# A change to a kernel

A Trainium2 kernel in raw Bass. Each change is traced through the code before it is run; then its result is given, and at the end why.

## The inputs

From the reference program:

~~~python
D_MODEL = 1024
BATCH = 1
SEQ = 256
DEPTH = 1
EPS = 1e-6
GRID_W = 64
D_MIX = D_MODEL
GLA_HEADS = 4
GLA_DK = 64
GLA_DV = 128
GLA_KEY_WIDTH = GLA_HEADS * GLA_DK
GLA_WIDTH = GLA_HEADS * GLA_DV
GLA_GATE_RANK = 16
GLA_GATE_NORM = 16.0
GLA_CHUNK = 64
ATT_HEADS = 8
ATT_KV_HEADS = 2
ATT_HEAD_DIM = 64
ATT_WIDTH = ATT_HEADS * ATT_HEAD_DIM
ATT_KV_WIDTH = ATT_KV_HEADS * ATT_HEAD_DIM
Q_BLOCK = 128
ROPE_THETA = 10000.0
N_GROUPS = 8
EXPERTS_PER_GROUP = 8
N_EXPERTS = N_GROUPS * EXPERTS_PER_GROUP
TOP_K = 2
D_EXPERT = 512
MOE_BLOCK = 128
IN_SIZES = (GLA_KEY_WIDTH, GLA_KEY_WIDTH, GLA_WIDTH, GLA_WIDTH,
            GLA_GATE_RANK, GLA_GATE_RANK,
            ATT_WIDTH, ATT_KV_WIDTH, ATT_KV_WIDTH)
D_IN = 2336
N_MEM = 256
NORM_EPS = 1e-6
NEG_INF = -1e30
MIX_WIDTH = D_MODEL
MOBA_WIDTH = MIX_WIDTH // 2
RET_WIDTH = MIX_WIDTH - MOBA_WIDTH
MOBA_HEAD_DIM = 64
MOBA_HEADS = MOBA_WIDTH // MOBA_HEAD_DIM
MOBA_BLOCK = 256
MOBA_TOPK = 3
MOBA_Q_BLOCK = 32
def setup_inputs(seed=0):
    out = dict(first_inputs(seed))
    for name, value in second_inputs(seed + 1).items():
        if name != "x":
            out[name + "_2"] = value
    return out
def setup_inputs(seed=0):
    import zlib
    import numpy as np
    out = dict(_drawn_inputs(seed))
    spreads = {}
    factors = {'gla_up_fwd_bias': 2.936,
     'gla_out_gain': 3.78,
     'q_norm_gain': 2.859,
     'k_norm_gain': 2.768,
     'b_group': 4.863,
     'b_expert': 5.897,
     'att_out_gain': 4.025,
     'norm2_gain': 2.816}
    for name, (base, spread) in spreads.items():
        noise = np.random.default_rng([zlib.crc32(name.encode()), seed]).standard_normal(out[name].shape)
        drawn = base * np.exp(spread * noise) if base else spread * noise
        out[name] = __import__('jax').numpy.asarray(drawn.astype(out[name].dtype))
    for name, factor in factors.items():
        out[name] = (out[name] * factor).astype(out[name].dtype)
    return out
~~~

## The kernel

This version passes the check below. Parts that the changes do not touch are left out, as marked.

~~~python
from contextlib import ExitStack
import numpy as np
import concourse.bass as bass
from concourse import mybir
F32 = mybir.dt.float32
I32 = mybir.dt.int32
ALU = mybir.AluOpType
ACT = mybir.ActivationFunctionType
AX = mybir.AxisListType
P = 128
SEQ, D = 256, 1024
TT = SEQ // P
KD = D // P
EPS = 1e-6
GLA_H, GLA_DK, GLA_DV, GLA_CHUNK, GLA_RANK = 4, 64, 128, 64, 16
GATE_NORM = 16.0
GQA_H, GQA_KV, HD = 8, 2, 64
NG, EPG, NE, F_EXP = 8, 8, 64, 512
# ... lines 19 to 24 left out
POST_SLOTS = (2, 3, 4, 5, 0)
# ... lines 26 to 37 left out
RING, SLOT = 6, 4096
TOK = 32
BATCH = 4
# ... lines 41 to 47 left out
FAR = 4096.0
GQA_PAIRS = [(0, 2), (1, 3), (4, 6), (5, 7)]
MOE_UNITS = [(part, q) for q in range(BATCH) for part in ("gate", "up", "down")]
assert len(MOE_UNITS) == 2 * RING
def shape_constants():
# ... lines 53 to 56 left out
    half = GLA_CHUNK // 2
# ... lines 58 to 61 left out
    cols = {
# ... lines 63 to 65 left out
        "ones": np.ones((P, P)),
        "rank8": np.tile(NG - np.arange(NG), (P, 1)),
        "slot": np.tile(np.arange(TOK), (P, 1)),
        "rounds": np.tile(TOK * np.arange(1, MAX_ROUNDS), (P, 1)),
# ... lines 70 to 83 left out
    at, n = {}, 0
    for name, a in cols.items():
        at[name] = (n, n + a.shape[1])
# ... lines 87 to 107 left out
    c2 = np.concatenate([np.asarray(a, f) for a in cols2.values()], 1)
    mask = np.concatenate([fwd, fwd, bwd, bwd], 1).astype(np.int32)
    return c1, at, c2, at2, mask
def build(nc, t_in, consts, out):
    c1_at, c2_at = consts["c1_at"], consts["c2_at"]
    with ExitStack() as ctx:
# ... lines 114 to 119 stand in the diff
                ("n", "mix mix2 pc pf"),
                ("tp", "n1 mm mix n2 pm mix2 pc pf"),
                ("Ta", "n1 mm mix n2 pm mix2 pc cmix pf"),
                ("Tv", "n1 mm mix n2 pm mix2 pc cmix pf")):
            base = 0
            for group in stages.split():
# ... lines 126 to 132 stand in the diff
            for stage, n in zip("in out in2 out2 cq co".split(), counts):
                if (stage, signal) != ("out", "ev0"):
                    counted[f"{stage}_{signal}"] = ("all_" + signal, base, 1)
                    base += n
        for signal in ("sc", "nm", "exp", "scaled", "ptp", "PT", "pv"):
            for stage, base in (("gqa", 0), ("moba", 8), ("cross", 14)):
                counted[f"{stage}_{signal}"] = ("attention_" + signal, base, 1)
        for signal, name in (("gs_mm", "sc"), ("gs_tp", "ptp"), ("gs_act", "exp"), ("gs_dve", "PT")):
            counted[signal] = ("attention_" + name, 22, 1)
        for signal, base in (("gu_mm", 0), ("down_mm", 4), ("down_fin", 8)):
            counted[signal] = ("ffn_mm", base, 1)
        counted["k_tp"], counted["att_sq"] = ("att_sum", TT, 1), ("gqa_sq", TT, 1)
        def gs_at(stage, i):
            last = GU_SEVEN - 1
            if stage in ("p1", "silu11", "p7", "p5", "silu384"):
                return at("gs_act", 5 * i + 1 + ("p1", "silu11", "p7", "p5", "silu384").index(stage))
# ... lines 149 to 155 stand in the diff
            if name not in sems:
                sems[name] = ctx.enter_context(nc.semaphore(name))
            return sems[name]
        def at(name, value):
            _, base, stride = counted.get(name, (name, 0, 1))
            return S(name), base + stride * value
        ring = sb("ring", RING * SLOT)
        x = sb("x", TT * D).rearrange("p (t d) -> p t d", t=TT)
        xn = sb("xn", TT * D).rearrange("p (t d) -> p t d", t=TT)
        xT_ = sb("xT", KD * SEQ)
        xT = xT_.rearrange("p (k s) -> p k s", k=KD)
# ... lines 167 to 174 left out
        col_gain = sb("col_gain", 7 * KD).rearrange("p (r k) -> p r k", r=7)
        moe_gain = sb("moe_gain", KD)[:, :]
# ... lines 177 to 179 left out
        def C1(name, lo=0, hi=None):
            a, b = c1_at[name]
            return c1[:, a + lo:(b if hi is None else a + hi)]
# ... lines 183 to 185 left out
        ident = C1("ident")
        bank = [ctx.enter_context(nc.psum_tensor(f"bank{i}", [P, 512], F32)) for i in range(8)]
# ... lines 188 to 190 left out
        def slot(g):
# ... lines 192 to 235 left out
        rt = [temp(128).rearrange("p (t e) -> p t e", t=TT) for _ in range(3)]
        r8 = [temp(16).rearrange("p (t e) -> p t e", t=TT) for _ in range(6)]
        rg = [temp(16).rearrange("p (t e) -> p t e", t=TT) for _ in range(4)]
        rs = [temp(TT) for _ in range(12)]
        picked = cut(2 * NE).rearrange("p (t e) -> p t e", t=TT)
        gate_of = cut(2 * NE).rearrange("p (t e) -> p t e", t=TT)
        place = cut(TT * (NE + BATCH)).rearrange("p (t e) -> p t e", t=TT)
        slots_now = cut(TOK)
        rounds_f = cut(8)
        sel = cut(2 * P).rearrange("p (t s) -> p t s", t=TT)
        sel_gate = cut(2 * P).rearrange("p (t s) -> p t s", t=TT)
        sel_gateT = cut(2 * P)
        xg = cut(KD * P).rearrange("p (k s) -> p k s", k=KD)
# ... lines 249 to 352 left out
        def product_bank(name, u, t):
            return 2 + u - 2 * t if name == "co" else (2 * u + t) % 4
# ... lines 355 to 360 left out
        def _(sp):
# ... lines 362 to 376 left out
            def moe_load(u, expert):
                part, _ = MOE_UNITS[u]
                w = t_in["w_" + part][0, expert].rearrange("e (p k) c -> p (e k c)", p=P)
                sp.dma_start(slot(PRE_UNITS + u), w).then_inc(S(f"moe_in{u % RING}"), 16)
# ... lines 381 to 385 left out
            def moe_slot_free(u, done):
                part, q = MOE_UNITS[u - RING]
                n = done + q + 1 if u >= RING else done - BATCH + q + 1
                sp.wait_ge(*at({"gate": "moe_g", "up": "moe_gu", "down": "moe_d"}[part], n))
# ... lines 390 to 392 left out
            def resident(dst, k, n, c, signal):
                sp.dma_start(dst.rearrange("p (k c) -> p k c", k=n), rows[:, k:k + n, c:c + D]).then_inc(S(signal), 16)
# ... lines 395 to 414 left out
            sp.wait_ge(*at("n2_n", TT))
            resident(xT_[:, :], 4, 2, D, "cvw_in")
            resident(mix_[:, :], 6, 2, D, "cvw_in")
            sp.wait_ge(*at("picked", TT))
# ... lines 419 to 442 left out
            for u, (src, view, signal, value) in enumerate(post):
                if u < POST_RING:
                    part, q = MOE_UNITS[RING + (POST_SLOTS[u] - G2) % RING]
                    sp.wait_ge(S("moe_d" if part == "down" else "moe_gu"), rounds * NE + (q + 2 - BATCH))
# ... lines 447 to 461 left out
        def _(pool):
# ... lines 463 to 478 left out
            def rstd(name, n, width, col, ready):
                pool.wait_ge(*at(f"{name}_ss", ready))
                pool.tensor_scalar(stat[:, col:col + n], stat[:, col:col + n], 1.0 / width, EPS, ALU.mult,
                                   ALU.add).then_inc(S("pool_chain"), 1)
# ... lines 483 to 505 left out
                rstd_tile("att", t, 2, 512)
# ... lines 507 to 513 left out
                rstd_tile("n2", t, 4)
            pool.wait_ge(*at("gate_sum", 1))
            pool.tensor_tensor(r8[4], r8[1], rs[5].unsqueeze(2).to_broadcast([P, TT, EPG]), ALU.mult).then_inc(S("pool_chain"), 1)
            pool_chain[0] += 1
            pool.wait_ge(*at("pool_chain", pool_chain[0]))
            pool.tensor_tensor(gate_of.rearrange("p t (g e) -> p t g e", g=NG), rg[2].unsqueeze(3).to_broadcast([P, TT, NG, EPG]),
                               r8[4].unsqueeze(2).to_broadcast([P, TT, NG, EPG]), ALU.mult).then_inc(S("gates"), 1)
# ... lines 521 to 544 left out
            pool.tensor_tensor(stat[:, 117:118], stat[:, 114:115], stat[:, 115:116], ALU.add).then_inc(S("pool_chain"), 1)
            pool.wait_ge(*at("pool_chain", pool_chain[0] + 1))
            pool.tensor_scalar(stat[:, 117:118], stat[:, 117:118], 1.0, EPS, ALU.mult, ALU.add).then_inc(S("pool_chain"), 1)
            pool.wait_ge(*at("pool_chain", pool_chain[0] + 2))
            pool.wait_ge(*at("last_ss", 3))
            pool.tensor_tensor(stat[:, 116:117], stat[:, 116:117], stat[:, 117:118], ALU.add).then_inc(S("pool_chain"), 1)
            pool.wait_ge(*at("pool_chain", pool_chain[0] + 3))
            pool.tensor_tensor(stat[:, 57:58], stat[:, 116:117], C1("neghalf", 0, 1), ALU.pow).then_inc(S("of_rstd"), 1)
        @block.tensor
        def _(pe):
            def transposes(name, src, t, b0=None):
                if b0 is None:
                    pe.wait_ge(*at(f"{name}_n", t + 1))
                    b0 = 4 + 2 * t
                for k in range(KD):
                    i = pe.transpose(bank[b0 + k // 4][:, (k % 4) * P:(k % 4 + 1) * P],
                                     src[:, t, k * P:(k + 1) * P], ident)
                i.then_inc(S(f"{name}_tp"), 1)
            def keep_clock(n, free):
                for _ in range(n):
                    pe.matmul(bank[free][:, 0:P], xn[:, 0, 0:P], xn[:, 0, 0:P], start=True, stop=True)
            def wait_T(name, t):
                pe.wait_ge(*at(f"{name}_Ta", t + 1))
                pe.wait_ge(*at(f"{name}_Tv", t + 1))
# ... lines 569 to 657 left out
            for t in range(TT):
                pe.wait_ge(*at(f"x_in{t}", 16))
                transposes("n1", x, t, 4 + 2 * t)
                if t == 0:
                    pe.wait_ge(*at("firstgain_in", 16))
                    pe.transpose(bank[3][:, 0:KD], gain_rows[0:KD, :], ident[0:KD, 0:KD]).then_inc(S("colgain_tp"), 1)
# ... lines 664 to 670 left out
            pe.transpose(bank[7][:, 0:7 * KD + 4], gain_rows, ident[0:7 * KD + 4, 0:7 * KD + 4]).then_inc(S("colgain_tp"), 1)
# ... lines 672 to 722 left out
            for t in range(TT):
                for r in range(2):
                    i = pe.transpose(bank[4][:, r * SEQ + t * P:r * SEQ + (t + 1) * P],
                                     kdup[:, t, r, :, :].rearrange("p u d -> p (u d)"), ident)
# ... lines 727 to 740 left out
            def gqa_turn(n):
# ... lines 742 to 744 left out
                for c in range(4):
                    i = pe.transpose(bank[4][:, c * P:(c + 1) * P], probs[:, n % 2, c * P:(c + 1) * P], ident)
# ... lines 747 to 760 left out
            def att_sums(t):
# ... lines 762 to 766 left out
                pe.matmul(bank[3][:, t:t + 1], att_fold[t], C1("ones", 0, 1), start=True, stop=True).then_inc(S("att_sum"), 1)
            def gla_transposes(t):
                pe.wait_ge(*at("mix_n", t + 1))
                if t == 0:
                    pe.wait_ge(*at("gla_sq", 4))
                else:
                    pe.wait_ge(*at("att_o", 2))
                for k in range(4):
                    i = pe.transpose(bank[6 - 2 * t + k // 2][:, (k % 2) * P:(k % 2 + 1) * P], mix[:, t, k * P:(k + 1) * P], ident)
                i.then_inc(S("mix_tp"), 1)
            def out_part(u, t, part):
                w = slot(OUT_G[u]).rearrange("p (k c) -> p k c", k=KD)
                pe.wait_ge(*at(f"w1_in{OUT_G[u] % RING}", 32))
                if part == "att":
                    pe.wait_ge(*at("att_o", t + 1))
                else:
                    wait_T("mix", t)
                for k in (range(4, KD) if part == "att" else range(4)):
                    a = att_oT[t][:, k - 4, :] if part == "att" else xT[:, k, t * P:(t + 1) * P]
                    i = pe.matmul(bank[product_bank("out", u, t)][:, :], a, w[:, k, :], start=(k == 4), stop=(k == 3))
                if part == "gla":
                    i.then_inc(S("out_mm"), 1)
            def gla_scores(r):
                pe.wait_ge(*at("gla_qk", 3 + r))
                for odd in range(2):
                    if r == 0:
                        pe.wait_ge(*at("rest_exp", odd + 1))
                    else:
                        pe.wait_ge(*at("gla_masked", odd + 1))
# ... lines 796 to 822 left out
            def gla_out(t):
# ... lines 824 to 826 left out
                for r in range(2):
# ... lines 828 to 834 left out
                    for di, ch in parts:
                        cc = 64 * (ch % 2)
                        n = ch - 1 if di == 0 else 2 - ch
                        for odd in range(2):
                            o = 64 * odd
                            i = pe.matmul(bank[6 + odd][cc:cc + 64, r * P:(r + 1) * P],
                                          decay_exp[o:o + 64, 2 * di + r, t, 1, cc:cc + 64],
                                          state[o:o + 64, 2 * di + r, n, :], start=False, stop=True,
                                          skip_group_check=True)
# ... lines 844 to 866 left out
            out_part(0, 0, "att")
            att_sums(1)
            gla_transposes(0)
            out_part(1, 0, "att")
            out_part(0, 0, "gla")
            gla_transposes(1)
            out_part(1, 0, "gla")
            out_part(0, 1, "att")
# ... lines 875 to 884 stand in the diff
                    i = pe.matmul(bank[t][:, 0:72], xT[:, k, t * P:(t + 1) * P], w_route[:, k, :], start=(k == 0),
# ... lines 886 to 906 stand in the diff
                    for t in range(TT):
# ... lines 908 to 915 stand in the diff
                it = c * NB + b
                def arrive(part, q):
                    u = MOE_UNITS.index((part, q))
                    pe.wait_ge(*at(f"moe_in{u % RING}", it * 32 + 16 * (u // RING + 1)))
                def hidden(part, q, dst, signal):
                    arrive(part, q)
                    w = slot(PRE_UNITS + MOE_UNITS.index((part, q))).rearrange("p (k c) -> p k c", k=KD)
                    for k in range(KD):
                        if (part, q, k) == ("gate", 0, 4):
                            pe.wait_ge(*at("moe_xg_v", it + 1))
                        for j in range(4):
                            i = pe.matmul(dst[TOK * j:TOK * (j + 1), 0:P], xg[:, k, TOK * q:TOK * (q + 1)],
                                          w[:, k, j * P:(j + 1) * P], start=(k == 0), stop=(k == KD - 1),
                                          tile_position=(0, TOK * j))
                    i.then_inc(S(signal), 1)
# ... lines 931 to 941 left out
                def down(q):
                    arrive("down", q)
                    w = slot(PRE_UNITS + MOE_UNITS.index(("down", q))).rearrange("p (k c) -> p k c", k=4)
                    pe.wait_ge(*at("moe_hT", it * BATCH + q + 1))
                    if q >= 2:
                        pe.wait_ge(*at("moe_y_a", it * (2 * BATCH) + 2 * q - 2))
                        pe.wait_ge(*at("moe_y_v", it * (2 * BATCH) + 2 * q - 2))
                    for k in range(4):
                        if (q, k) == (BATCH - 1, 2):
                            pe.wait_ge(*at("moe_half", it * 16 + 16))
                        for m in range(4):
                            i = pe.matmul(bank[6 + q % 2][TOK * m:TOK * (m + 1), 0:SEQ],
                                          hT[:, q % 2, TOK * k:TOK * (k + 1)], w[:, k, SEQ * m:SEQ * (m + 1)],
                                          start=(k == 0), stop=(k == 3), tile_position=(0, TOK * m))
                    i.then_inc(S("moe_d"), 1)
                pe.wait_ge(*at("moe_xg_a", it + 1))
                for q in range(BATCH):
                    if q < 2:
                        pe.wait_ge(*at("moe_xadd", it * 4 + 1 + q))
                    hidden("gate", q, bank[q % 2], "moe_g")
# ... lines 962 to 980 left out
                for n in range(4):
                    t, half = n // 2, n % 2
                    if n < 2:
                        pe.wait_ge(*at("moe_y_a", it * (2 * BATCH) + 2 * BATCH - 1 + half))
                        pe.wait_ge(*at("moe_y_v", it * (2 * BATCH) + 2 * BATCH - 1 + half))
# ... lines 986 to 1189 left out
            def gate_up_products(i):
                (b11, b12, b21, b22), (t1, t2, t4) = gate_up_parts(i)
                s1, s2, s3, s4 = gs_S
                def block_product(m, left, right, first):
                    for k in range(4):
                        j = pe.matmul(gate_up_bank(i, m), left[:, k, :], right[:, k, :, :], start=(first and k == 0), stop=(k == 3),
                                      skip_group_check=not first)
# ... lines 1197 to 1247 left out
            for part in range(2):
                down_product(4, "P4", part, part + 1)
                down_product(5, "P4", part, part + 1).then_inc(S("down_fin"), 1)
        @block.scalar
        def _(act):
            A = nc.scalar.activation
            act_chain = [0]
            def link(i):
                i.then_inc(S("act_chain"), 1)
                act_chain[0] += 1
                act.wait_ge(*at("act_chain", act_chain[0]))
# ... lines 1259 to 1265 left out
            def evac_T(name, gain=None, dst=xT, tiles=range(TT), b0=(4, 6)):
                for t in tiles:
                    act.wait_ge(*at(f"{name}_tp", t + 1))
                    src = bank[b0[t]]
                    if gain is None:
                        i = A(dst[:, 0:4, t * P:(t + 1) * P], src[:, :].rearrange("p (k s) -> p k s", k=4), ACT.Copy)
                    else:
                        for k in range(4):
                            i = A(dst[:, k, t * P:(t + 1) * P], src[:, k * P:(k + 1) * P], ACT.Copy,
                                  scale=col_gain[:, gain, k:k + 1])
                    i.then_inc(S(f"{name}_Ta"), 1)
# ... lines 1277 to 1290 left out
            def in_evac(u):
                c, n = IN_UNITS[u]
                act.wait_ge(*at("in_mm", 2 * u + 1))
                A(proj[:, 0, c:c + n], bank[0][:, 0:n], ACT.Copy, scale=stat[:, 0:1]).then_inc(S("in_ev0"), 1)
# ... lines 1295 to 1313 left out
            for i4 in range(4):
# ... lines 1315 to 1317 left out
                A(key_exp[:, i4, :, :], b.rearrange("p (t w c) -> p t w c", t=TT, w=2)[:, :, 0, :], ACT.Exp,
                  scale=-1.0 / GATE_NORM).then_inc(S("sum_exp"), 1)
            for di in range(2):
                act.wait_ge(*at("rest_mm", di + 1))
                A(key_rest[:, di, :, :].rearrange("p t c -> p (t c)"), bank[6 + di][:, :], ACT.Exp,
                  scale=1.0 / GATE_NORM).then_inc(S("rest_exp"), 1)
            act.wait_ge(*at("gqk_tp", 1))
            A(gqT[:, :, :].rearrange("p r s -> p (r s)"), bank[5][:, :], ACT.Copy, scale=GLA_DK ** -0.5
              ).then_inc(S("gqkT"), 1)
            act.wait_ge(*at("gqa_tp", 1))
            for r in range(2):
                A(gqa_qT[:, 2 * r:2 * r + 2, :].rearrange("p r s -> p (r s)"), bank[2 + r][:, :], ACT.Copy,
                  scale=HD ** -0.5).then_inc(S("gqa_T"), 1)
# ... lines 1331 to 1339 left out
            def gla_copies(t):
                act.wait_ge(*at("gla_o", t + 1))
                for odd in range(2):
                    src = bank[6 + odd][:, 0:2 * P].rearrange("p (r d) -> p r d", r=2)
                    for dst, f, name in ((o_gla[:, t, :], ACT.Copy, "gla_oc"), (gate_tmp[:, 1, t, :], ACT.Square, "gla_sq")):
# ... lines 1345 to 1348 left out
            def mix_evac(t):
                act.wait_ge(*at("mix_tp", t + 1))
                A(xT[:, 0:2, t * P:(t + 1) * P], bank[6 - 2 * t][:, 0:2 * P].rearrange("p (k s) -> p k s", k=2), ACT.Copy
# ... lines 1352 to 1361 left out
            gqa_exp(6)
            gla_copies(0)
            gqa_exp(7)
            silu_gate(0)
            gla_copies(1)
            silu_gate(1)
# ... lines 1368 to 1377 stand in the diff
            act.wait_ge(*at("route_d", 1))
            A(rg[1], rg[0], ACT.Exp).then_inc(S("route_e"), 1)
            act.wait_ge(*at("route_d", 2))
            A(r8[4], r8[2], ACT.Exp).then_inc(S("route_e"), 1)
            act.wait_ge(*at("moegain_in", 16))
            def gathered(it):
                act.wait_ge(*at("moe_xg_mm", it * 2 + 1))
# ... lines 1385 to 1391 stand in the diff
                it = c * NB + b
                act.wait_ge(*at("moe_selT_tp", it + 1))
                A(sel_gateT, bank[5][:, 0:SEQ], ACT.Copy).then_inc(S("moe_selT"), 1)
                for q in range(BATCH):
                    rows_at = bass.ds(b * CV_COLS, CV_COLS)
                    homes = [(moe_v[:, :, rows_at], kept_v), (moe_k[:, :, rows_at], kept_k)]
                    homes = [(home, kept.rearrange("p (t c) -> p t c", t=TT)) for home, kept in homes]
                    if q == 2:
                        act.wait_ge(*at("cvw_in", 48))
                        act.wait_ge(*at("ckw_in", 96))
                        for home, kept in homes:
                            A(kept, home, ACT.Copy)
                    act.wait_ge(*at("moe_g", it * BATCH + q + 1))
                    A(eg[:, q % 2, :], bank[q % 2][:, 0:P], ACT.Silu).then_inc(S("moe_e"), 1)
                    if q == BATCH - 1:
                        act.wait_ge(*at("moe_gu", it * BATCH + BATCH))
                        gathered(it + 1)
                    act.wait_ge(*at("moe_d", it * BATCH + q + 1))
                    for m in (0, 2):
                        A(y_batch[TOK * q:TOK * (q + 1), SEQ * m:SEQ * (m + 1)],
                          bank[6 + q % 2][TOK * m:TOK * (m + 1), 0:SEQ], ACT.Copy).then_inc(S("moe_y_a"), 1)
                    if q == BATCH - 1:
                        for home, kept in homes:
                            i = A(home, kept, ACT.Copy)
                        i.then_inc(S("moe_v_ev"), 1)
            for t in range(TT):
                act.wait_ge(S("moe_xadd"), rounds * (4 * NB) + 2 + 2 * t)
                square("fin", x, 6, mix, t)
                evac_T("pm", 1, tiles=(t,))
            def evac_even(name, n, dst_of, bank_of, scale=1.0):
                for u in range(n):
                    act.wait_ge(*at(f"{name}_mm", 2 * u + 1))
                    A(dst_of(u), bank_of(u), ACT.Copy, scale=scale).then_inc(S(f"{name}_ev0"), 1)
# ... lines 1425 to 1427 left out
            def in2_evac(u):
# ... lines 1429 to 1431 left out
                A(proj2[:, 0, IN2_UNITS[u]:IN2_UNITS[u] + 512], bank[0][:, :], ACT.Copy, scale=in2_scale[:, 0:1]).then_inc(S("in2_ev0"), 1)
# ... lines 1433 to 1447 left out
            for r in range(2):
                act.wait_ge(*at("m_tp", r + 1))
                A(two_chunks(m_qT, r), bank[2 + r][:, :], ACT.Copy, scale=HD ** -0.5).then_inc(S("m_T"), 1)
# ... lines 1451 to 1458 left out
            A(two_chunks(r_qT, 0), bank[6][:, :], ACT.Copy).then_inc(S("r_T"), 1)
            in2_evac(5)
            for t in range(TT):
                act.wait_ge(*at("ret_o", t + 1))
                A(r_square[:, t, :], bank[6 + t][:, :], ACT.Square).then_inc(S("ret_sq"), 1)
                A(ret_o[:, t, :], bank[6 + t][:, :], ACT.Copy).then_inc(S("ret_oc"), 1)
# ... lines 1465 to 1473 left out
            def y_half(name, t):
                for u in range(2):
                    act.wait_ge(*at(f"{name}_mm", 2 * u + t + 1 if name == "down" else 2 * t + u + 1))
                    A(y[:, t, 512 * u:512 * (u + 1)], bank_y(name, u, t)[:, :], ACT.Copy).then_inc(S(f"{name}_ev{t}"), 1)
# ... lines 1478 to 1512 left out
            def gate_up_turned(i):
                j = 2 * (GU_FIRST + i)
                act.wait_ge(*at("gs_tp", i + 1))
                A(ffT[:, j:j + 2, :].rearrange("p k s -> p (k s)"), bank[7][:, :], ACT.Copy).then_inc(S("ff_h"), 2)
            act.wait_ge(*at("ff_h", 4))
            for i in range(GU_SEVEN):
# ... lines 1519 to 1522 left out
                A(p1, gate_up_bank(i, 0), ACT.Copy).then_inc(S("gs_act"), 1)
# ... lines 1524 to 1528 left out
                A(p7, gate_up_bank(i, 2), ACT.Copy).then_inc(S("gs_act"), 1)
# ... lines 1530 to 1532 left out
                A(p5, gate_up_bank(i, 3), ACT.Copy).then_inc(S("gs_act"), 1)
# ... lines 1534 to 1536 left out
            A(down_p1, DOWN_BANK["P1"][:, :], ACT.Copy).then_inc(S("down_p1"), 1)
            y_square("down", "of", 56, 0)
            for n, c in enumerate(LAST_PARTS):
                act.wait_ge(*at("down_ev1", n + 1))
                A(xn[:, 1, c], y[:, 1, c], ACT.Square, scale=D ** -0.5, accum_out=stat[:, 114 + n:115 + n]).then_inc(S("last_ss"), 1)
        @block.vector
        def _(dve):
            V = nc.vector
            dve_chain = [0]
            V.memset(xn[:, 0, 0:P], 0.0).then_inc(S("clock_in"), 1)
            def link(i):
                i.then_inc(S("dve_chain"), 1)
                dve_chain[0] += 1
                dve.wait_ge(*at("dve_chain", dve_chain[0]))
            def scaled(name, src, col, gain=None, dst=xn, signal=None, tiles=range(TT)):
                for t in tiles:
# ... lines 1553 to 1558 left out
                    i.then_inc(S(signal or f"{name}_n"), 1)
            def evac_T(name, gain=None, dst=xT, tiles=range(TT), b0=(4, 6)):
                for t in tiles:
                    dve.wait_ge(*at(f"{name}_tp", t + 1))
                    src = bank[b0[t] + 1]
                    if gain is None:
                        i = V.tensor_copy(dst[:, 4:8, t * P:(t + 1) * P], src[:, :].rearrange("p (k s) -> p k s", k=4))
                    else:
                        i = V.tensor_tensor(dst[:, 4:8, t * P:(t + 1) * P], src[:, :].rearrange("p (k s) -> p k s", k=4),
                                            col_gain[:, gain, 4:8].unsqueeze(2).to_broadcast([P, 4, P]), ALU.mult)
                    i.then_inc(S(f"{name}_Tv"), 1)
            dve.wait_ge(*at("colgain_tp", 1))
            V.tensor_copy(col_gain[:, 0, :], bank[3][:, 0:KD]).then_inc(S("colgain"), 1)
# ... lines 1572 to 1586 left out
            V.tensor_tensor(col_gain[:, 1, :], col_gain[:, 1, :], col_gain[:, 6, :], ALU.mult).then_inc(S("colgain"), 1)
# ... lines 1588 to 1600 left out
            for t in range(TT):
                dve.wait_ge(*at("gate_ln", t + 1))
                V.scalar_tensor_tensor(la[:, t, :], bank[6 + t][:, :], 0.0, gate_tmp[:, 0, t, :], ALU.min,
                                       ALU.subtract).then_inc(S("la"), 1)
# ... lines 1605 to 1669 left out
            def att_gained(t):
                dve.wait_ge(*at("att_sq", t + 1))
                V.tensor_tensor(att_oT[t], bank[5][:, :].rearrange("p (k s) -> p k s", k=4),
                                att_col.unsqueeze(2).to_broadcast([P, 4, P]), ALU.mult).then_inc(S("att_o"), 1)
            def att_fold_squares(t):
# ... lines 1675 to 1677 left out
                V.tensor_tensor(q[:, 0, :], q[:, 0, :], q[:, 1, :], ALU.add).then_inc(S("att_folded"), 1)
# ... lines 1679 to 1685 left out
            def gla_squares_sum(t):
                dve.wait_ge(*at("gla_sq", 2 * (t + 1)))
                V.tensor_reduce(stat[:, 8 + 4 * t:12 + 4 * t], gate_tmp[:, 1, t, :].rearrange("p (h d) -> p h d", h=GLA_H),
                                AX.X, ALU.add).then_inc(S("gla_ss"), 1)
# ... lines 1690 to 1758 left out
            mix_evac(1)
            def add_out(name, t, u):
                xs = x[:, t, 512 * u:512 * (u + 1)]
                dve.wait_ge(*at(f"{name}_mm", 2 * t + u + 1))
                V.scalar_tensor_tensor(xs, bank[(2 * u + t) % 4][:, :], stat[:, 2 + t:3 + t], xs, ALU.mult, ALU.add
                                       ).then_inc(S(f"{name}_ev{t}"), 1)
# ... lines 1765 to 1773 stand in the diff
            V.memset(stat[:, 123:124], 0.0).then_inc(S("moe_d"), 1)
# ... lines 1775 to 1785 stand in the diff
                ranked, group, most = rg[3][:, t, :], rg[2][:, t, :], rs[11][:, t:t + 1]
                own_group = rt[0][:, t, :].rearrange("p (g e) -> p g e", g=NG)
# ... lines 1788 to 1793 stand in the diff
                link(V.tensor_reduce(r8[0][:, t, :], own_group.rearrange("p g e -> p e g"), AX.X, ALU.add))
                above, below = (rt[n][:, t, :].rearrange("p (i j) -> p i j", i=EPG) for n in (1, 2))
                other = r8[0][:, t, :].unsqueeze(1).to_broadcast([P, EPG, EPG])
                own = r8[0][:, t, :].unsqueeze(2).to_broadcast([P, EPG, EPG])
                V.tensor_tensor(above, other, own, ALU.is_gt)
                link(V.tensor_tensor(below, other, own, ALU.is_ge))
                link(V.copy_predicated(rt[1][:, t, :], C1("lower", 0, NE).bitcast(I32), rt[2][:, t, :]))
                link(V.tensor_reduce(r8[3][:, t, :], above, AX.X, ALU.add))
# ... lines 1802 to 1832 stand in the diff
            link(V.tensor_tensor(r8[1], r8[4], r8[5], ALU.mult))
# ... lines 1834 to 1846 stand in the diff
                    it = c * NB + b
                    dve.wait_ge(*at("moe_sel", it + 1))
                    for t in range(TT):
                        i = V.tensor_tensor(
                            sel_gate[:, t, :].rearrange("p (q j) -> p q j", q=BATCH),
                            sel[:, t, :].rearrange("p (q j) -> p q j", q=BATCH),
                            gate_of[:, t, bass.ds(b * BATCH, BATCH)].unsqueeze(2).to_broadcast([P, BATCH, TOK]),
                            ALU.mult)
                    i.then_inc(S("moe_selg"), 1)
                    dve.wait_ge(*at("moe_xg_mm", it * 2 + 2))
                    dve.wait_ge(*at("moe_selg", it + 1))
                    select(bass.ds(b * BATCH + BATCH, BATCH))
                    for q in range(BATCH):
                        dve.wait_ge(*at("moe_e", it * BATCH + q + 1))
                        dve.wait_ge(*at("moe_gu", it * BATCH + q + 1))
# ... lines 1862 to 1865 left out
                        dve.wait_ge(*at("moe_h", it * BATCH + q + 1))
                        V.transpose(hT[:, q % 2, :], hx[:, q % 2, :, :].rearrange("p j f -> p (j f)")
                                    ).then_inc(S("moe_hT"), 1)
                        if q == BATCH - 1:
                            gathered(it + 1)
                        dve.wait_ge(*at("moe_d", it * BATCH + q + 1))
                        for m in (1, 3):
                            V.tensor_copy(y_batch[TOK * q:TOK * (q + 1), SEQ * m:SEQ * (m + 1)],
                                          bank[6 + q % 2][TOK * m:TOK * (m + 1), 0:SEQ]).then_inc(S("moe_y_v"), 1)
                        if q == 2:
                            for n, kept in enumerate((kept_v, kept_k)):
                                V.copy_predicated(kept, first_round.bitcast(I32), bank[4][:, n * P:(n + 1) * P])
                    for n in range(4):
                        t, half = n // 2, n % 2
                        xs = x[:, t, half * 512:(half + 1) * 512]
                        dve.wait_ge(*at("moe_cmb", it * 4 + n + 1))
# ... lines 1882 to 1888 stand in the diff
            def evac_odd(name, n, dst_of, bank_of, scale=None):
                for u in range(n):
                    dve.wait_ge(*at(f"{name}_mm", 2 * u + 2))
                    if scale is None:
                        i = V.tensor_copy(dst_of(u), bank_of(u))
                    else:
                        i = V.tensor_scalar(dst_of(u), bank_of(u), scale, None, ALU.mult)
# ... lines 1896 to 1898 left out
            evac_T("pm", 1)
# ... lines 1900 to 1907 left out
            def rope(c0, nh, hw, name):
                v = proj2[:, :, c0:c0 + nh * HD].rearrange("p t (h d) -> p t h d", d=HD)
                lo, hi = v[:, :, :, 0:hw], v[:, :, :, hw:2 * hw]
                cos, sin = (C2(f"{name}_{f}").rearrange("p (t d) -> p t d", t=TT).unsqueeze(2)
                            .to_broadcast([P, TT, nh, hw]) for f in ("cos", "sin"))
# ... lines 1913 to 1916 left out
                link(V.tensor_tensor(lo, tmp[0], tmp[1], ALU.subtract))
                V.tensor_tensor(hi, tmp[2], tmp[3], ALU.add).then_inc(S("rope"), 1)
            def moba_max(n):
# ... lines 1920 to 1925 left out
                link(V.tensor_tensor(p, bank[2 + n % 2][:, :].rearrange("p (j s) -> p j s", s=w),
                                     C2("causal", 2 * P - w, 2 * P).unsqueeze(1).to_broadcast([P, len(heads), w]), ALU.add))
                V.tensor_reduce(negmax[:, c:c + 2 * len(heads) - 1:2], p, AX.X, ALU.max, negate=True
                                ).then_inc(S("moba_nm"), 1)
            def moba_scale(n):
                t, heads = MOBA_GROUPS[n]
                w, c = (t + 1) * P, MOBA_H * t + heads[0]
                c = slice(c, c + 2 * len(heads) - 1, 2)
# ... lines 1934 to 1997 left out
            for t in range(TT):
                dve.wait_ge(*at("ret_sq", t + 1))
                V.tensor_reduce(stat[:, 40 + RET_H * t:40 + RET_H * (t + 1)],
                                r_square[:, t, :].rearrange("p (h d) -> p h d", h=RET_H), AX.X, ALU.add).then_inc(S("ret_ss"), 1)
# ... lines 2002 to 2022 left out
            def add_normed(of, col, signal, t, parts=1):
                dve.wait_ge(*at(f"{of}_rstd", t + 1))
                for n in range(parts):
                    c = slice(n * D // parts, (n + 1) * D // parts)
                    V.scalar_tensor_tensor(x[:, t, c], y_gained[:, c], stat[:, col + t:col + t + 1], x[:, t, c],
                                           ALU.mult, ALU.add).then_inc(S(signal), 1)
# ... lines 2029 to 2074 left out
            def down_sums(n):
# ... lines 2076 to 2085 left out
                V.tensor_tensor(t4, b21, t2, ALU.subtract).then_inc(S("down_T"), 1)
            def gate_up_sums(i, part):
# ... lines 2088 to 2097 left out
                else:
                    V.tensor_tensor(t4, b21, t2, ALU.subtract).then_inc(S("gs_dve"), 1)
# ... lines 2100 to 2117 left out
            for i in range(GU_SEVEN):
# ... lines 2119 to 2146 left out
                V.tensor_tensor(c12, p1, gate_up_bank(i, 3), ALU.add).then_inc(S("gs_dve"), 1)
# ... lines 2148 to 2153 left out
            def down_join(dst, a, b, ready, signal=None):
                dve.wait_ge(*at("down_fin", ready))
                i = V.tensor_tensor(dst, a, b, ALU.add)
                if signal:
                    i.then_inc(S(signal), 1)
# ... lines 2159 to 2201 left out
~~~

## The check

Each version is built for the chip and then run in the instruction-level simulator with its race detector on. The run must end, and the outputs must be finite and agree with the reference within bounds. A version can fail by a data race, a semaphore race, a deadlock, NaN or inf, wrong values, a read of memory that it has not written, or a refusal by the build. The simulator fills memory that was never written with NaN and refuses most reads of bytes that still belong to an earlier tile.

## Change 1, to the kernel above

~~~diff
--- before.py
+++ after.py
@@ -114,6 +114,7 @@
         def sb(name, cols, dt=F32):
             return ctx.enter_context(nc.sbuf_tensor(name, [P, cols], dt))
         sems, counted = {}, {}
+        STAGE_COUNTS = {("n2", "tp"): 3, ("n2", "Ta"): 3, ("n2", "Tv"): 1}
         for signal, stages in (
                 ("ss", "n1 mm att n2 fin pm om+pc oc+pf of"),
                 ("rstd", "n1 mm gqa att n2 fin pm ret om+pc oc+pf of"),
@@ -126,7 +127,7 @@
                 names = group.split("+")
                 for i, stage in enumerate(names):
                     counted[f"{stage}_{signal}"] = ("all_" + signal, base + i + 1 - len(names), len(names))
-                base += (1 if group == "gqa" else TT) * len(names)
+                base += STAGE_COUNTS.get((group, signal), (1 if group == "gqa" else TT) * len(names))
         for signal, counts in (("mm", (10, 4, 12, 4, 4, 4)), ("ev0", (5, 2, 6, 2, 2, 2)),
                                ("ev1", (5, 2, 6, 2, 2, 2))):
             base = 0
@@ -149,7 +150,7 @@
             if stage == "sums":
                 return at("gs_dve", max(4 * i - 2, 1))
             return at("gs_dve", {"mult11": 4 * i + 3, "join": 4 * i + 4, "mult384": 4 * i + 5}[stage] - (i == last))
-        for signal in ("moe_g", "moe_gu", "moe_d"):
+        for signal in ("moe_g", "moe_gu", "moe_d", "moe_sel"):
             counted[signal] = (signal, 1, 1)
         def S(name):
             name = counted.get(name, (name,))[0]
@@ -875,10 +876,16 @@
             out_part(0, 1, "gla")
             pe.wait_ge(*at("out_ev0", 2))
             transposes("n2", x, 0, 4)
-            out_part(1, 1, "att")
-            out_part(1, 1, "gla")
+            def second_rows(half):
+                pe.wait_ge(*at("out_ev1", half + 1))
+                for k in range(4):
+                    i = pe.transpose(bank[6 + half][:, k * P:(k + 1) * P], x[:, 1, (4 * half + k) * P:(4 * half + k + 1) * P], ident)
+                i.then_inc(S("n2_tp"), 1)
             def route(t, ks):
-                wait_T("n2", t)
+                if t == 0:
+                    wait_T("n2", 0)
+                else:
+                    pe.wait_ge(*at("n2_Ta", 2 + ks[0] // 4))
                 if (t, ks[0]) == (0, 0):
                     pe.wait_ge(*at("route_in", 64))
                 for k in ks:
@@ -886,21 +893,35 @@
                                   stop=(k == KD - 1))
                 if ks[-1] == KD - 1:
                     i.then_inc(S("route_mm"), 1)
-            route(0, range(0, 4))
-            pe.wait_ge(*at("out_ev1", 2))
-            transposes("n2", x, 1, 4)
-            route(0, range(4, KD))
-            route(1, range(KD))
+            out_part(1, 1, "att")
+            second_rows(0)
+            out_part(1, 1, "gla")
+            route(0, range(KD))
+            second_rows(1)
+            route(1, range(0, 4))
+            route(1, range(4, KD))
+            def first_gather(t, half):
+                for k in range(4 * half, 4 * half + 4):
+                    i = pe.matmul(bank[2 + half][:, (k % 4) * P:(k % 4 + 1) * P], xn[:, t, k * P:(k + 1) * P], sel[:, t, :],
+                                  start=(t == 0 and k % 4 == 0), stop=(t == TT - 1), skip_group_check=True)
+                return i
             pe.wait_ge(*at("picked", 1))
-            pe.matmul(bank[2][:, 0:NE], C1("before"), picked[:, 0, :], start=True, stop=True)
-            pe.matmul(bank[3][:, 0:NE], C1("ones"), picked[:, 0, :], start=True, stop=False).then_inc(S("place_mm"), 1)
+            pe.matmul(bank[4][:, 0:NE], C1("before"), picked[:, 0, :], start=True, stop=True).then_inc(S("place_mm"), 1)
+            pe.matmul(bank[5][:, 0:NE], C1("ones"), picked[:, 0, :], start=True, stop=False)
             pe.matmul(bank[7][:, 0:NE], C1("ones"), picked[:, 0, :], start=True, stop=False)
-            keep_clock(8, 4)
+            keep_clock(2, 6)
+            pe.wait_ge(*at("n2_n", 1))
+            pe.wait_ge(*at("moe_sel", 0))
+            for half in range(2):
+                first_gather(0, half)
             pe.wait_ge(*at("picked", 2))
-            pe.matmul(bank[3][:, 0:NE], C1("before"), picked[:, 1, :], start=False, stop=True).then_inc(S("place_mm"), 1)
+            pe.matmul(bank[5][:, 0:NE], C1("before"), picked[:, 1, :], start=False, stop=True).then_inc(S("place_mm"), 1)
             pe.matmul(bank[7][:, 0:NE], C1("ones"), picked[:, 1, :], start=False, stop=True).then_inc(S("total_mm"), 1)
-            keep_clock(2, 4)
+            keep_clock(2, 6)
             pe.wait_ge(*at("n2_n", TT))
+            pe.wait_ge(*at("moe_sel", 1))
+            for half in range(2):
+                first_gather(1, half).then_inc(S("moe_xg_mm"), 1)
             def gather(it, half):
                 pe.wait_ge(*at("moe_sel", it + 1))
                 for k in range(4 * half, 4 * half + 4):
@@ -908,8 +929,6 @@
                         i = pe.matmul(bank[2 + half][:, (k % 4) * P:(k % 4 + 1) * P], xn[:, t, k * P:(k + 1) * P],
                                       sel[:, t, :], start=(t == 0), stop=(t == TT - 1))
                 i.then_inc(S("moe_xg_mm"), 1)
-            for half in range(2):
-                gather(0, half)
             pe.wait_ge(*at("rounds_ready", 1))
             rounds = pe.value_load(rounds_i[0:1, 0:1], min_val=1, max_val=MAX_ROUNDS)
             with pe.Fori(0, rounds) as c, pe.Fori(0, NB) as b:
@@ -1368,10 +1387,21 @@
             att_squares(1)
             mix_evac(0)
             mix_evac(1)
-            for t in range(TT):
+            def second_evac(half):
+                act.wait_ge(*at("n2_tp", 2 + half))
+                for k in range(4):
+                    i = A(xT[:, 4 * half + k, P:2 * P], bank[6 + half][:, k * P:(k + 1) * P], ACT.Copy,
+                          scale=col_gain[:, 5, 4 * half + k:4 * half + k + 1])
+                i.then_inc(S("n2_Ta"), 1)
+            for t in range(TT):
+                if t == 1:
+                    second_evac(0)
                 act.wait_ge(*at(f"out_ev{t}", 2))
                 square("n2", x, 4, mix, t)
-                evac_T("n2", 5, tiles=(t,), b0=(4, 4))
+                if t == 0:
+                    evac_T("n2", 5, tiles=(0,))
+                else:
+                    second_evac(1)
                 act.wait_ge(*at("n2_rstd", t + 1))
                 A(xn[:, t, :].rearrange("p (k q) -> p q k", k=KD), x[:, t, :].rearrange("p (q k) -> p q k", k=KD), ACT.Copy,
                   scale=stat[:, 4 + t:5 + t]).then_inc(S("n2_n"), 1)
@@ -1385,7 +1415,10 @@
                 for k in range(4):
                     i = A(xg[:, k, :], bank[2][:, k * P:(k + 1) * P], ACT.Copy, scale=moe_gain[:, k:k + 1])
                 i.then_inc(S("moe_xg_a"), 1)
-            gathered(0)
+            act.wait_ge(*at("moe_xg_mm", 2))
+            for k in range(4, KD):
+                i = A(xg[:, k, :], bank[3][:, (k - 4) * P:(k - 3) * P], ACT.Copy, scale=moe_gain[:, k:k + 1])
+            i.then_inc(S("moe_xg_v"), 1)
             act.wait_ge(*at("rounds_ready", 1))
             rounds = act.value_load(rounds_i[0:1, 0:1], min_val=1, max_val=MAX_ROUNDS)
             with act.Fori(0, rounds) as c, act.Fori(0, NB) as b:
@@ -1765,9 +1798,7 @@
             add_out("out", 0, 0)
             add_out("out", 0, 1)
             add_out("out", 1, 0)
-            evac_T("n2", 5, tiles=(0,), b0=(4, 4))
-            add_out("out", 1, 1)
-            evac_T("n2", 5, tiles=(1,), b0=(4, 4))
+            evac_T("n2", 5, tiles=(0,))
             V.memset(stat[:, 120:121], 0.0).then_inc(S("moe_xadd"), 4)
             V.memset(stat[:, 122:123], 0.0).then_inc(S("moe_g"), 1)
             V.memset(stat[:, 125:126], 0.0).then_inc(S("moe_gu"), 1)
@@ -1775,11 +1806,12 @@
             V.memset(stat[:, 124:125], 0.0).then_inc(S("moe_v_ev"), 1)
             V.memset(stat[:, 126:127], 0.0).then_inc(S("moe_half"), 16 * (NB - 1))
             V.memset(first_round, 1.0)
-            V.tensor_copy(slots_now, C1("slot"))
+            V.tensor_copy(slots_now, C1("slot")).then_inc(S("moe_round"), 1)
+            add_out("out", 1, 1)
             lg, le = logits[:, :, 0:NG], logits[:, :, NG:]
             def over(v, n):
                 return v.unsqueeze(2).to_broadcast([P, TT, n])
-            def pick(t):
+            def pick(t, between=None):
                 dve.wait_ge(*at("route_mm", t + 1))
                 dve.wait_ge(*at("n2_rstd", t + 1))
                 link(V.scalar_tensor_tensor(logits[:, t, :], bank[t][:, 0:72], stat[:, 4 + t:5 + t], b_route, ALU.mult, ALU.add))
@@ -1788,6 +1820,8 @@
                 link(V.tensor_reduce(rs[0][:, t:t + 1], lg[:, t, :], AX.X, ALU.max))
                 link(V.scalar_tensor_tensor(ranked, lg[:, t, :], rs[0][:, t:t + 1], C1("rank8"), ALU.is_equal, ALU.mult))
                 link(V.tensor_reduce(most, ranked, AX.X, ALU.max))
+                if between:
+                    between()
                 link(V.scalar_tensor_tensor(own_group, ranked.unsqueeze(2).to_broadcast([P, NG, EPG]), most,
                                             le[:, t, :].rearrange("p (g e) -> p g e", g=NG), ALU.is_equal, ALU.mult))
                 V.tensor_scalar(group, ranked, most, None, ALU.is_equal)
@@ -1802,31 +1836,38 @@
                 V.scalar_tensor_tensor(picked[:, t, :].rearrange("p (g e) -> p g e", g=NG),
                                        r8[3][:, t, :].unsqueeze(1).to_broadcast([P, NG, EPG]), 1.5,
                                        group.unsqueeze(2).to_broadcast([P, NG, EPG]), ALU.is_lt, ALU.mult).then_inc(S("picked"), 1)
+            def first_select(t):
+                dve.wait_ge(*at("picked", t + 1))
+                link(V.tensor_scalar(rt[0][:, t, :], picked[:, t, :], FAR, -FAR, ALU.mult, ALU.add))
+                dve.wait_ge(*at("place_mm", t + 1))
+                link(V.tensor_tensor(place[:, t, 0:NE], bank[4 + t][:, 0:NE], rt[0][:, t, :], ALU.add))
+                V.tensor_tensor(sel[:, t, :].rearrange("p (q j) -> p q j", q=BATCH),
+                                slots_now.unsqueeze(1).to_broadcast([P, BATCH, TOK]),
+                                place[:, t, 0:BATCH].unsqueeze(2).to_broadcast([P, BATCH, TOK]), ALU.is_equal
+                                ).then_inc(S("moe_sel"), 1)
             pick(0)
-            pick(1)
-            dve.wait_ge(*at("picked", 2))
-            link(V.tensor_scalar(rt[0], picked, FAR, -FAR, ALU.mult, ALU.add))
-            V.tensor_tensor(rg[0], lg, over(rs[0], NG), ALU.subtract).then_inc(S("route_d"), 1)
-            for t in range(TT):
-                dve.wait_ge(*at("place_mm", t + 1))
-                i = V.tensor_tensor(place[:, t, 0:NE], bank[2 + t][:, 0:NE], rt[0][:, t, :], ALU.add)
-            link(i)
+            pick(1, lambda: first_select(0))
+            first_select(1)
             def select(b):
                 for t in range(TT):
                     i = V.tensor_tensor(sel[:, t, :].rearrange("p (q j) -> p q j", q=BATCH),
                                         slots_now.unsqueeze(1).to_broadcast([P, BATCH, TOK]),
                                         place[:, t, b].unsqueeze(2).to_broadcast([P, BATCH, TOK]), ALU.is_equal)
                 i.then_inc(S("moe_sel"), 1)
-            select(slice(0, BATCH))
-            V.tensor_scalar(place[:, :, NE:], place[:, :, 0:BATCH], -float(TOK), None, ALU.add)
+            V.tensor_tensor(rg[0], lg, over(rs[0], NG), ALU.subtract).then_inc(S("route_d"), 1)
             link(V.tensor_reduce(rs[1], r8[0], AX.X, ALU.max))
             V.tensor_tensor(r8[2], r8[0], over(rs[1], EPG), ALU.subtract).then_inc(S("route_d"), 1)
-            V.tensor_scalar(r8[5], r8[3], 1.5, None, ALU.is_lt)
             dve.wait_ge(*at("total_mm", 1))
             link(V.tensor_reduce(rs[2][0:1, 0:1], bank[7][0:1, 0:NE], AX.X, ALU.max))
             link(V.tensor_scalar(rounds_f[0:1, 0:7], C1("rounds")[0:1, :], rs[2][0:1, 0:1], 1.0, ALU.is_lt, ALU.add,
                                  accum_out=rounds_f[0:1, 7:8]))
             V.tensor_copy(rounds_i[0:1, 0:1], rounds_f[0:1, 7:8]).then_inc(S("rounds_ready"), 1)
+            dve.wait_ge(*at("moegain_in", 16))
+            dve.wait_ge(*at("moe_xg_mm", 1))
+            V.tensor_tensor(xg[:, 0:4, :], bank[2][:, :].rearrange("p (k s) -> p k s", k=4),
+                            moe_gain[:, 0:4].unsqueeze(2).to_broadcast([P, 4, P]), ALU.mult).then_inc(S("moe_xg_a"), 1)
+            V.tensor_scalar(place[:, :, NE:], place[:, :, 0:BATCH], -float(TOK), None, ALU.add)
+            V.tensor_scalar(r8[5], r8[3], 1.5, None, ALU.is_lt)
             dve.wait_ge(*at("route_e", 1))
             V.tensor_reduce(rs[3], rg[1], AX.X, ALU.add)
             dve.wait_ge(*at("route_e", 2))
@@ -1834,13 +1875,11 @@
             link(V.tensor_reduce(rs[4], r8[1], AX.X, ALU.add))
             link(V.tensor_tensor(rs[5], rs[3], rs[4], ALU.mult))
             V.reciprocal(rs[5], rs[5]).then_inc(S("gate_sum"), 1)
-            dve.wait_ge(*at("moegain_in", 16))
             rounds = dve.value_load(rounds_i[0:1, 0:1], min_val=1, max_val=MAX_ROUNDS)
             def gathered(it):
                 dve.wait_ge(*at("moe_xg_mm", it * 2 + 2))
                 V.tensor_tensor(xg[:, 4:8, :], bank[3][:, :].rearrange("p (k s) -> p k s", k=4),
                                 moe_gain[:, 4:8].unsqueeze(2).to_broadcast([P, 4, P]), ALU.mult).then_inc(S("moe_xg_v"), 1)
-            gathered(0)
             dve.wait_ge(*at("gates", 1))
             with dve.Fori(0, rounds) as c:
                 with dve.Fori(0, NB) as b:
@@ -1882,7 +1921,7 @@
                         V.tensor_tensor(xs, xs, bank[n][:, :], ALU.add).then_inc(S("moe_xadd"), 1)
                 V.memset(first_round, 0.0)
                 V.tensor_scalar(slots_now, slots_now, float(TOK), None, ALU.add).then_inc(S("moe_round"), 1)
-                dve.wait_ge(*at("moe_round", c + 1))
+                dve.wait_ge(*at("moe_round", c + 2))
             dve.wait_ge(*at("moe_xadd", rounds * (4 * NB) + 4))
             V.memset(stat[:, 121:122], 0.0).then_inc(S("moe_x"), 1)
             dve.wait_ge(*at("finalgain_in", 16))
~~~

### Trace

1. The hunks in order, facts only.
- Counters: `STAGE_COUNTS` gives n2 three `tp`, three `Ta` and one `Tv`. `moe_sel` gets base 1.
- PE: new `second_rows(half)` goes to bank 6+half. It is placed between `out_part(1, 1, "att")` and `out_part(1, 1, "gla")` (half 0) and after `route(0, range(KD))` (half 1). `route(1)` waits only on `n2_Ta`.
- PE: the place matmuls move from banks 2/3 to 4/5, and `keep_clock` moves to bank 6. `first_gather` fills banks 2/3 per tile, and the old `gather(0, half)` goes.
- ACT: `second_evac(half)` writes `xT[:, 4*half+k, P:2*P]` from bank 6+half. The first `xg` work becomes k 4..7 with `moe_xg_v`.
- DVE: `evac_T` for n2 covers tile 0 only, and `add_out("out", 1, 1)` comes after the memsets. `slots_now` increments `moe_round`. `first_select(t)` is new, and `xg[:, 0:4]` goes to DVE with `moe_xg_a`. The loop-end wait becomes `c + 2`.

2. Counts for n2. In `all_tp` the stages n1, mm and mix take 6, so the n2 base is 6. PE increments to 7 (`transposes("n2", x, 0, 4)`), 8 (`second_rows(0)`) and 9 (`second_rows(1)`). ACT waits on 7 in `evac_T`, then on `at("n2_tp", 2 + half)` = 8 and 9. `Ta` has one increment from `evac_T` and two from `second_evac`; `Tv` has one. These match 3, 3 and 1, so pm starts at the right base.

3. Do the transposes of x read finished data? `add_out("out", 1, 0)` gives `out_ev1` 1 and covers `x[:, 1, 0:512]`. `second_rows(0)` waits `out_ev1` 1 and reads columns 0..511. Half 1 waits for 2. Both are ordered.

4. Are banks 6 and 7 free at `second_rows`? Their last printed users are the tile 0 mix transposes (`bank[6 - 2 * t + k // 2]`, banks 6 and 7). `wait_T("mix", 0)` in `out_part(0, 0, "gla")` precedes, so they have been emptied.

5. What does ACT overwrite in `second_evac(0)`? It writes `xT[:, 0..3, 128:256]`. Who still reads these bytes? `out_part(u, t, "gla")` runs `for k in range(4)` with `a = xT[:, k, t * P:(t + 1) * P]`. For (1, 1) that is `xT[:, 0..3, 128:256]`, the evacuated mix of tile 1, exactly the same bytes.

6. PE order around it: `out_part(1, 1, "att")`, whose operand is `att_oT[1]`; then `second_rows(0)`, which increments `n2_tp` to 8; then `out_part(1, 1, "gla")`, four matmuls ending in `out_mm` 4. ACT's permission is value 8, raised before those four matmuls are even issued. PE completes matmuls in program order, so value 8 says that the earlier ones have ended and nothing about these later ones.

7. Does another wait on ACT cover `out_mm` 4? Before `second_evac(0)`, ACT waits on `out_ev0` 2 (the products of tile 0, `out_mm` 1 and 2), `n2_tp` 1 and `n2_rstd` 1, which Pool computes from the tile 0 square. None descends from `out_mm` 4. The wait `act.wait_ge(*at(f"out_ev{t}", 2))` with t = 1 would cover it through `add_out("out", 1, 1)`, but it is placed after `if t == 1: second_evac(0)`. The old code had `transposes("n2", x, 1, 4)` behind `out_ev1` 2, which ordered the same overwrite. That protection is gone for half 0. The read on PE and the write on ACT are unordered.

8. Could `xT` at that point be a different home? `mix_evac` writes `xT[:, 0:2, t * P:(t + 1) * P]`, `second_evac` names the same `xT`, and no rotation occurs. The overlap is real. In time, ACT first has a square, an evacuation, the Pool rstd and the `xn` write to do, so values may come out right in a typical run. No semaphore establishes it.

9. Half 1 writes `xT[:, 4..7, 128:256]` after `n2_tp` 9, itself after `out_ev1` 2, so all out products are over. Route tile 0 reads columns 0..127 only. This is closed.

10. Deadlock around here: `second_rows(1)` waits for `out_ev1` 2. DVE reaches `add_out("out", 1, 1)` after tile 0's evacuation, which needs only `n2_tp` 1, and `out_mm` 4 is already issued on PE. Progress holds.

11. Place and selection: `first_select(0)` waits on `picked` 1 and `place_mm` 1, reads bank 4 and writes `sel[:, 0]`, making raw `moe_sel` 1. PE waits `at("moe_sel", 0)` = 1. Tile 1 gives 2, for `at("moe_sel", 1)` = 2. DVE's in-loop wait `it + 1` is 2 at it = 0, the next `select` makes 3, and `gather(1)` waits for 3. Bank 4 is read while PE works on banks 5, 7 and 6, so no bank is shared. The scratch `rt[0][:, 0, :]` is disjoint from pick(1)'s `rt[0][:, 1, :]`.

12. `first_gather` uses start only at t = 0, k % 4 == 0. By the Trainium skill's PSUM page, the first start clears the bank's bits, later columns find them clear and overwrite, and tile 1 then adds. Each of banks 2 and 3 gets one start, so the sums are right. Bank 3's product (1,1) was read before `out_ev1` 2, on which PE waited.

13. `keep_clock(2, 6)` reads `xn[:, 0, 0:P]`. `route(1)` waited for `n2_Ta` 2, an ACT increment issued after tile 0's `xn` write, and ACT is strict FIFO. Bank 6 was emptied by the same evacuation. The explicit `n2_n` 1 wait guards the first gather.

14. First `xg`: DVE increments `moe_xg_a` after reading bank 2, ACT increments `moe_xg_v` after bank 3, once each. PE's waits on `it + 1` are met. `moe_round` goes to 1 before the loop and 2 after c = 0, and the wait is `c + 2` = 2. If Pool or SP use `moe_round` or `moe_sel`, that lies in omitted lines, as may part of what orders SP's load of `xT_` beside the printed wait on `n2_n`.

15. Weighing: steps 5 to 7 give an unordered write/read on `xT[:, 0:4, 128:256]` between ACT's `second_evac(0)` and PE's `out_part(1, 1, "gla")`. It exists on every schedule as a missing order and comes before the router and MoE work. Everything else printed closes. The race detector is expected to report this before any value comparison.

Verdict before the run: it fails with a data race (chance of passing: 6 in 100).

### Result

The version failed with a data race.

~~~text
RaceCondition: Single-core race (core 0)
WRITE(xT) without proper synchronization with prior op READ(xT) which is PE instruction #373, but this WRITE is only synchronized with PE instructions through #372.
Prior Instruction I-1004 :  PE Matmult wait:S[all_Tv]>=6 out=[dt.float32@bank3_set:[[512, 128], [1, 512]]] in=[dt.float32@ring_set+4096:[[24576, 128], [1, 512]], dt.float32@xT_set+128:[[2048, 128], [1, 128]]] start_tensor_calc=False stop_tensor_calc=False tile_size=(128, 128) tile_position=(0, 0) 
Current Instruction I-3052 : ACT Activation wait:S[all_tp]>=8 out=[dt.float32@xT_set+128:[[2048, 128], [1, 128]]] in=[dt.float32@bank6_set:[[512, 128], [1, 128]], 0, dt.float32@col_gain_set+40:[[56, 128], [1, 1]], 0] func=ActivationFunctionType.Copy 
~~~

## Trying a fix

Steps 5 to 7 found this: PE #373 reads `xT_set+128`, the k = 0 matmul of `out_part(1, 1, "gla")`; ACT I-3052, waiting for `all_tp` 8, is ordered only through #372, the last transpose of `second_rows(0)`. ACT must wait for `out_mm` 4, leaving PE's order unchanged.

~~~diff
--- before.py
+++ after.py
@@ -1396,4 +1396,5 @@
             for t in range(TT):
                 if t == 1:
+                    act.wait_ge(*at("out_mm", 4))
                     second_evac(0)
                 act.wait_ge(*at(f"out_ev{t}", 2))
~~~

`out_mm` 4 is raised by the last matmul of `out_part(1, 1, "gla")`, and PE finishes matmuls in order, so all four reads precede the overwrite. PE reaches it without needing `second_evac(0)`: `out_ev1` 1 and the tile 1 mix evacuations come earlier, so no cycle appears. The count is the one `add_out("out", 1, 1)` uses. The remaining risk is a hidden fault in the router or MoE reordering, or against left-out waits; passing is likely. Chance of passing: 80 in 100.

The patched version failed with a data race.

~~~text
RaceCondition: Single-core race (core 0)
READ(big) without proper synchronization with prior op WRITE(big) which is DVE instruction #175, but this READ is only synchronized with DVE instructions through #171.
Prior Instruction I-3796 : DVE TensorScalarPtr out=[dt.float32@big_set+608:[[6144, 128], [1, 16]]] in=[dt.float32@big_set+576:[[6144, 128], [1, 16]], 1.5] op0=AluOpType.is_lt reverse0=False op1=AluOpType.bypass reverse1=False apply_transpose=False is_tensor_scalar_addr=False is_scalar_tensor_tensor=False is_tensor_tensor_scan=False negate_second_output=False 
Current Instruction I-3800 : DVE TensorTensor wait:S[route_e]>=2 out=[dt.float32@big_set+544:[[6144, 128], [1, 16]]] in=[dt.float32@big_set+592:[[6144, 128], [1, 16]], dt.float32@big_set+608:[[6144, 128], [1, 16]]] op=AluOpType.mult  update:S[dve_chain]++1
~~~

### A second try, on top of the first

The run shows that the first fault is gone; another, which it hid, now shows. DVE #175 (I-3796) writes `big_set+608`, which is `r8[5]`, with `is_lt` 1.5. I-3800, the linked product `r8[1]` from `r8[4]` and `r8[5]`, reads it. DVE is ordered with itself only through #171, the linked `rounds_f` sum: then come `rounds_i` #172, the `xg` product #173, `place` #174 and `r8[5]` #175. The wait for `route_e` covers no DVE write. The old code had `r8[5]` before the links of `rs[2]` and `rounds_f`; the change moved it behind both. The repair needs an explicit drain or a DVE increment awaited between write and read. Linking the moved line supplies it and keeps its new place. The moved `place` line precedes that link too, so its in-loop read is covered.

~~~diff
--- before.py
+++ after.py
@@ -1869,5 +1869,5 @@
                             moe_gain[:, 0:4].unsqueeze(2).to_broadcast([P, 4, P]), ALU.mult).then_inc(S("moe_xg_a"), 1)
             V.tensor_scalar(place[:, :, NE:], place[:, :, 0:BATCH], -float(TOK), None, ALU.add)
-            V.tensor_scalar(r8[5], r8[3], 1.5, None, ALU.is_lt)
+            link(V.tensor_scalar(r8[5], r8[3], 1.5, None, ALU.is_lt))
             dve.wait_ge(*at("route_e", 1))
             V.tensor_reduce(rs[3], rg[1], AX.X, ALU.add)
~~~

`link` increments `dve_chain` on the `r8[5]` write and makes DVE wait for it, so the product reads finished data. `link` keeps its own running count, so later links on DVE still match; a left-out wait on `dve_chain` elsewhere is unlikely. No deadlock can come from an engine waiting for its own earlier instruction. The other moved DVE lines recount as ordered. A further fault in the loop or in left-out Pool and SP waits remains possible. Chance of passing: 82 in 100.

The patched version passed the check.

The pass confirms that both races are gone; the first patch alone did not pass, the second was not run without the first, and the version was not run on a chip. The patch cures the missing orders. It gives up overlap of `second_evac(0)` with the gla products. "The wait for `route_e` covers no DVE write" is false: it covers those up to the second `route_d`, not `r8[5]`. The remark on a left-out `dve_chain` wait guesses.

## Why change 1 failed

The first message shows the rule: a wait covers an engine's instructions only up to the one whose increment met it. Before the change `out_ev1` 2 stood ahead of `transposes("n2", x, 1, 4)`. No semaphore holds ACT back on a chip either, so wrong values are possible there (not run). Within the Vector engine too, the check asks for an awaited increment, from the Vector write itself or from a later Vector compute instruction, or an explicit drain, before its reader; the links behind `r8[5]` gave such an increment before the change.

The trace in hindsight. Steps 5 to 7 decided the first fault, by comparing the gla operand's bytes with what `n2_tp` 8 covers.

Step 15, "Everything else printed closes", is false: the moved `r8[5]` write was unordered with its reader, as the second run showed. On trn2 the Trainium skill's vector page measured one intervening op as enough, and the reduce into `rs[3]` intervenes, so a chip may not have shown this fault.

Step 14 left the omitted Pool and SP lines open; the patched version leaves them unchanged and passed.

To carry over. When a transpose and its evacuation move ahead of remaining matmuls, check that some wait before the evacuation still covers the last matmul that reads the bytes it overwrites. When a Vector write moves past a chain wait, check that another wait still covers it before its reader.
